# Modulated block: SSD and retention scans, gating, and output projection

A Trainium2 kernel in Tile, and a series of changes to it. Each change is traced through the code, then its result is given.

The kernel projects a modulated, normalised input with float32 weights that `split` cuts into a high and a low `F32R` part, each product being three matmuls in PSUM. `gemm_wide` makes the retention operands per 128-token chunk, and `gemm_pair` makes two 128-channel results from seven weight pieces by a Strassen-like scheme, four of whose operands are sums in `sh` and `sl`. `feed` keeps weight loads and splits ahead of `take`, within the slots of the tags `raw`, `whi` and `wlo`. Convolutions, gates, the scan steps of `s_steps` and `r_steps` and the final `fin` steps are queued by `job` with a time, and `slot`, called between matmuls, issues those whose time has come. The framework derives all semaphores from the order in which the code issues reads and writes, so the job times decide which value a step reads.

## The inputs

The reference program's inputs, by name, type and shape:

~~~text
x_prompt: float32 [1, 128, 1024]
x_sample: float32 [1, 512, 1024]
state_ssd: float32 [1, 1, 2, 16, 128, 64]
state_ret: float32 [1, 1, 2, 8, 64, 128]
c: float32 [1, 1024]
c_ctx: float32 [1024]
w_mod: float32 [1, 1024, 3072]
b_mod: float32 [1, 3072]
norm_pre_w: float32 [1, 1024]
norm_post_w: float32 [1, 1024]
w_in: float32 [1, 1024, 6176]
conv_w: float32 [1, 3, 2048]
conv_b: float32 [1, 2048]
ssd_A_log: float32 [1, 2, 16]
ssd_dt_bias: float32 [1, 2, 16]
ssd_D: float32 [1, 16]
ssd_norm_w: float32 [1, 1024]
ret_decay: float32 [1, 2, 8]
ret_norm_w: float32 [1, 1024]
w_out: float32 [1, 2048, 1024]
~~~

## The kernel

This version passes the check below. Parts that the changes do not touch are left out, as marked.

~~~python
from contextlib import ExitStack
import numpy as np
import concourse.bacc as bacc
import concourse.bass as bass
import concourse.tile as tile
from concourse import mybir
from concourse.bass_utils import run_bass_kernel_spmd
F32 = mybir.dt.float32
F32R = mybir.dt.float32r
AF = mybir.ActivationFunctionType
ALU = mybir.AluOpType
PSUM = bass.MemoryType.PSUM
DRAM = bass.MemoryType.DRAM
P = 128
D = 1024
KT = 8
T = 640
TW = 644
HW = 322
NCK = 5
EPS = 1e-6
Z0, XS0, B0, C0, DT0, Q0, K0, V0, G0 = 0, 1024, 2048, 2560, 3072, 3104, 3616, 4128, 5152
PK_CC, PK_C, PK_NPW, PK_BSH, PK_BSC = 0, 8, 16, 24, 32
PK_CW0, PK_CW1, PK_CW2, PK_CB = 40, 56, 72, 88
PK_SNW, PK_RNW, PK_D, PK_RDP = 104, 112, 120, 128
PK_DTB, PK_AL, PK_RDB = 136, 168, 200
PK_N = 216
CU, CL, CDU, CDL, CPOS, CONE, CTP, CS0 = 0, 128, 256, 384, 512, 640, 768, 784
CN = 784
START = """
# ... lines 31 to 36 left out
def plan():
    want = []
    def load(m, rows, cols, more=None):
        want.append(("load", [(m, rows, cols)] + ([more] if more else [])))
    def pair(a, b):
        lo, hi = list(range(4)), list(range(4, 8))
        a11, a12, a21, a22 = (("w_in", k, [(c, c + P)]) for c in (a, b) for k in (lo, hi))
        load(*a11)
        want.append(("sum", (-1, 1)))
        load(*a21, a22)
        load(*a11, a21)
        load(*a12)
        want.append(("sum", (-4, -1)))
        load(*a22)
    for p in range(4):
        vg = [(a + p * 256, a + p * 256 + 256) for a in (V0, G0)]
        for k in range(KT):
            load("w_in", [k], vg)
        qk = [(Q0 + p * P, Q0 + (p + 1) * P), (K0 + p * P, K0 + (p + 1) * P)]
        if p == 0:
            for k in range(KT):
                load("w_in", [k], qk + [(DT0, DT0 + 32)])
        else:
            for k in range(0, KT, 2):
                load("w_in", [k, k + 1], qk)
            pair(Z0 + (p - 1) * 256, Z0 + (p - 1) * 256 + P)
        pair(B0 + p * P, C0 + p * P)
        pair(XS0 + p * 256, XS0 + p * 256 + P)
    pair(Z0 + 768, Z0 + 768 + P)
    for half, cb in ((1, 0), (1, 2), (0, 0), (0, 2)):
        for k in range(KT):
            load("w_out", [8 * half + k], [(cb * 256, cb * 256 + 512)])
    return want
def sources():
    at, size, order = {}, 0, []
    for kind, of in plan():
        for m, rows, cols in of if kind == "load" else ():
            key = (m, tuple(rows), tuple(cols))
            if key not in at:
                at[key] = size
                size += len(rows) * sum(b - a for a, b in cols)
                order.append((m, rows, cols))
    return at, size, order
def tiled(w, rows, ranges):
    n = len(rows)
    parts = [w[rows[0] * P:(rows[0] + n) * P, a:b].reshape(n, P, b - a) for a, b in ranges]
    return np.concatenate(parts, axis=2).transpose(1, 0, 2)
def constants():
    j = np.arange(P, dtype=np.float32)[:, None]
    i = np.arange(P, dtype=np.float32)[None, :]
    p = np.arange(P)[:, None]
    parts = [
        i >= j, i <= j, np.maximum(i - j, 0), np.maximum(j - i, 0),
# ... lines 90 to 96 left out
    inv = (np.float32(10000.0) ** (-np.arange(0, 32, 2, dtype=np.float32) / np.float32(32))).astype(np.float32)
    row = (tok // 64).astype(np.float32)[:, None] * inv
    col = (tok % 64).astype(np.float32)[:, None] * inv
    cos = np.concatenate([np.cos(row), np.cos(row), np.cos(col), np.cos(col)], axis=1)
    sin = np.concatenate([-np.sin(row), np.sin(row), -np.sin(col), np.sin(col)], axis=1)
    rope = np.stack([cos, sin], axis=1).reshape(4, P, 2, 64).transpose(1, 0, 2, 3)
    return np.ascontiguousarray(cst), idt, np.ascontiguousarray(rope.astype(np.float32))
def body(ctx, tc, io):
    nc = tc.nc
    vec, act, pool, sp, pe = nc.vector, nc.scalar, nc.gpsimd, nc.sync, nc.tensor
    def sb(name, bufs=1, side=None):
        return ctx.enter_context(tc.tile_pool(name=name, bufs=bufs, side=side))
    const = sb("const")
    hp = sb("hp")
    wp = sb("wp")
    pg = ctx.enter_context(tc.tile_pool(name="pg", bufs=5, space=PSUM))
    pi = ctx.enter_context(tc.tile_pool(name="pi", bufs=3, space=PSUM))
    dp = ctx.enter_context(tc.tile_pool(name="dp", bufs=1, space=DRAM))
    last = {}
    def mm(out, a, b, start, stop, big=False, again=False):
        r = pe.matmul(out, lhsT=a, rhs=b, start=start, stop=stop, skip_group_check=again)
        if big:
            last["mm"] = getattr(r, "ins", r)
    def stt(out, in0, s, in1, op0=ALU.mult, op1=ALU.add, eng=vec):
        eng.scalar_tensor_tensor(out=out, in0=in0, scalar=s, in1=in1, op0=op0, op1=op1)
    def tt(out, a, b, op, eng=vec):
        return eng.tensor_tensor(out=out, in0=a, in1=b, op=op)
    def bank(name):
        return pi.tile([P, 512], F32, tag="i", name=name)
    pk = const.tile([P, PK_N], F32, name="pk")
    cst = const.tile([P, CN], F32, name="cst")
    idt = const.tile([P, P + 2], F32, name="idt")
    rope = const.tile([P, 4, 2, 64], F32, name="rope")
    act.dma_start(out=pk, in_=io["pk"])
    act.dma_start(out=idt, in_=io["idt"])
    tl = const.tile([P, 1], F32, name="tl")
    vec.memset(tl, 0.0)
    act.activation(tl, tl, AF.Tanh)
    ident = idt[:, 0:P]
    mU, mL = cst[:, CU:CU + P], cst[:, CL:CL + P]
    ones = cst[:, CONE:CONE + P]
    def pkc(base, n=0):
        return pk[:, base + n:base + n + 1]
    hh = hp.tile([P, KT, TW], F32R, name="hh")
    hl = hp.tile([P, KT, TW], F32R, name="hl")
    want = plan()
    where = sources()[0]
    state = {"ld": 0, "sp": 0, "use": 0}
    pieces, split_of, late = {}, {}, {}
    def load(n):
        kind, of = want[n]
        nk, c = (4, P) if kind == "sum" else (len(of[0][1]), sum(b - a for a, b in of[0][2]))
        raw = pieces[n] = wp.tile([P, nk, c], F32, tag="raw", name="raw", bufs=9)
        for i, (m, rows, cols) in enumerate(of if kind == "load" else ()):
            a = P * where[m, tuple(rows), tuple(cols)]
            src = io["ws"][a:a + P * nk * c].rearrange("(p x) -> p x", p=P)
            out = raw.rearrange("p k c -> p (k c)")
            if i:
                pool.dma_start(out=out, in_=src, accum_op=ALU.add)
            else:
                sp.dma_start(out=out, in_=src)
    def split(n):
        raw = pieces[n]
        for m, d in ((n, (-1, 1)), (n + 4, (-4, -1))):
            if m < len(want) and want[m] == ("sum", d):
                tt(pieces[m], pieces[m + d[0]], pieces[m + d[1]], ALU.add)
        k = n - len(want) + KT
        if k >= 0:
            if not late:
                late["h"] = hp.tile([P, KT, 512], F32R, tag="hh", name="wlh")
                late["l"] = hp.tile([P, KT, 512], F32R, tag="hl", name="wll")
            hi, lo = late["h"][:, k:k + 1], late["l"][:, k:k + 1]
        else:
            hi = wp.tile(list(raw.shape), F32R, tag="whi", name="whi", bufs=4)
            lo = wp.tile(list(raw.shape), F32R, tag="wlo", name="wlo", bufs=4)
        act.copy(hi, raw)
        tt(lo, raw, hi.bitcast(F32), ALU.subtract)
        split_of[n] = (hi, lo)
    def feed():
        first = len(want) - KT
        while state["ld"] < min(len(want), state["sp"] + 8, state["use"] + 11):
            load(state["ld"])
            state["ld"] += 1
        while state["sp"] < min(first, state["ld"], state["use"] + 3):
            split(state["sp"])
            state["sp"] += 1
        if state["use"] > first - KT and first <= state["sp"] < state["ld"]:
            split(state["sp"])
            state["sp"] += 1
    def take():
        feed()
        n = state["use"]
        state["use"] += 1
        pieces.pop(n)
        return split_of.pop(n)
    jobs = []
    clock = {"slot": 0}
    def slot():
        feed()
        clock["slot"] += 1
        while jobs and jobs[0][0] <= clock["slot"]:
            jobs.pop(0)[2]()
    def job(steps, first, last):
        top = max(t for t, _ in steps)
        for n, (t, f) in enumerate(steps):
            jobs.append((first + t * (last - first) / top, len(jobs) + n, f))
        jobs.sort(key=lambda x: x[:2])
    def finish(until):
        while jobs and jobs[0][0] <= until:
            jobs.pop(0)[2]()
    dpl = sb("dpl")
    dt = dpl.tile([P, NCK, 32], F32, name="dt")
    cum = dpl.tile([P, NCK, 32], F32, name="cum")
    dmc = dpl.tile([P, NCK, 16], F32, name="dmc")
    ncf = dpl.tile([P, NCK, 16], F32, name="ncf")
    wt = dpl.tile([P, NCK, 32], F32, name="wt")
    els = dpl.tile([P, 4, 2, 16], F32, name="els")
    lamb = dpl.tile([P, 16], F32, name="lamb")
    lamp = dpl.tile([P, 8], F32, name="lamp")
    rtail = dpl.tile([P, 16], F32, name="rtail")
    rdec = dpl.tile([P, 8], F32, name="rdec")
    nrm = dpl.tile([P, 16], F32, name="nrm")
    mhalf = dpl.tile([P, 16], F32, name="mhalf")
    pool.memset(mhalf, -0.5)
    cumd = dp.tile([NCK, 4, 8, P], F32, name="cumd")
    ecumd = dp.tile([NCK, 4, 8, P], F32, name="ecumd")
    mixd = dp.tile([16, P, T], F32, name="mixd")
    rp = tc.alloc_tile_pool(name="rp", bufs=1, side="right")
    tp = tc.alloc_tile_pool(name="tp", bufs=1, side="right")
    st_ = tc.alloc_tile_pool(name="st", bufs=1, side="right")
    sh = tp.tile([P, 4, 4, HW], F32R, name="sh")
    sl = tp.tile([P, 4, 4, HW], F32R, name="sl")
    rows = {}
    zero = st_.tile([P, KT, 2], F32, name="zero")
# ... lines 231 to 234 left out
    def off(t):
        return t * P + 2 * (t > 0)
    def h_row(kt):
        if kt not in rows:
            r = rows[kt] = st_.tile([P, TW], F32, tag=f"h{min(kt, 4)}", name="h32", bufs=1 if kt < 4 else 2)
            for a in (P, TW - 2):
                pool.memset(r[:, a:a + 2], 0.0)
        return rows[kt]
# ... lines 243 to 256 left out
    def load_wm(kt):
        wm = st_.tile([P, KT, 256], F32, tag="wm", name="wm", bufs=3)
        sp.dma_start(out=wm.rearrange("p k c -> p (k c)"), in_=io["wm"][kt])
        wm_t[kt] = wm
    def load_w(_):
        load(state["ld"])
        state["ld"] += 1
    def split_w(_):
        split(state["sp"])
        state["sp"] += 1
    def load_x(t):
        xt = st_.tile([P, D + 1], F32, tag="x", name="x", bufs=5)
        pool.memset(xt[:, D:], (EPS * D) ** 0.5)
        sp.dma_start(out=xt[:, 0:D], in_=io["x"][t * P:(t + 1) * P, :])
        xs_t.append(xt)
    sc_ = st_.tile([P, KT, 32], F32, name="silc")
    th = st_.tile([P, 16], F32, name="thc")
# ... lines 274 to 277 left out
    bs1 = st_.tile([P, 8], F32, name="bs1")
    vec.tensor_scalar(bs1, pk[:, PK_BSC:PK_BSC + 8], 1.0, None, op0=ALU.add)
    ss = st_.tile([P, NCK], F32, name="ss")
    rs = st_.tile([P, NCK], F32, name="rs")
    junk = sh.rearrange("p k q t -> p (k q t)")[:, 0:D + 1]
    def norm_x(t):
        act.activation(junk, xs_t[t], AF.Square, scale=1.0 / 32, accum_out=ss[:, t:t + 1])
        tt(rs[:, t:t + 1], ss[:, t:t + 1], mhalf[:, 0:1], ALU.pow, eng=pool)
        scale_x(t, slice(0, P), vec)
    def scale_x(t, q, eng):
        eng.tensor_scalar(xs_t[t][:, q], xs_t[t][:, q], rs[:, t:t + 1], None, op0=ALU.mult)
    mods = {}
    wz = st_.tile([P, P], mybir.dt.bfloat16, name="wz")
    pool.memset(wz, 0.0)
    def warm(n):
        wps = bank("warm")
        for _ in range(4 * n):
            mm(wps[:, 0:P], wz, wz, True, True)
    def mod_a(kt):
        m = bank("mod")
        wm = wm_t.pop(kt)
        for k in range(KT):
            g = 32 * (k % 4)
            mm(m[g:g + 32, 0:256], sc_[:, k, :], wm[:, k, :], k < 4, k >= 4)
        ms = st_.tile([P, 256], F32, tag="ms", name="ms", bufs=2)
        vec.tensor_copy(ms, m[:, 0:256])
        mods[kt] = (m, ms)
    ash_t, h_last = {}, {}
    def mod_b(kt):
        m, ms = mods.pop(kt)
        mm(m[:, 256:258], ms[:, 0:P], idt[:, P:P + 2], True, True)
        mm(m[:, 258:260], ms[:, P:256], idt[:, P:P + 2], True, True)
        ash = ash_t[kt] = st_.tile([P, 4], F32, tag="ash", name="ash", bufs=3)
        vec.tensor_scalar(ash[:, 0:2], m[:, 256:258], pkc(PK_BSH, kt), None, op0=ALU.add)
        vec.tensor_scalar(ash[:, 2:4], m[:, 258:260], bs1[:, kt:kt + 1], pkc(PK_NPW, kt), op0=ALU.add, op1=ALU.mult)
# ... lines 313 to 328 left out
    def rest_x(t):
        with tc.issue_after(h_last[t]):
            scale_x(t, slice(P, D), vec)
    def gemm0(kt, t):
        wh, wl = split_of[kt]
        s = slice(off(t), off(t) + P)
        mm(acc[t], hh[:, kt, s], wh[:, 0], kt == 0, False)
        mm(acc[t], hh[:, kt, s], wl[:, 0], False, False)
        mm(acc[t], hl[:, kt, s], wh[:, 0], False, kt == KT - 1)
    acc = [pg.tile([P, 512], F32, tag="g", name="acc0") for _ in range(5)]
# ... lines 339 to 358 left out
    R = {}
    def r_tile(p, n):
        shape = dict(qk=[P, NCK, 4, 64]).get(n, [P, NCK, 256])
        R.setdefault(p, {})[n] = rp.tile(shape, F32, tag="r" + n, name="r" + n)
    def ev_v(p, t, ps):
        act.copy(R[p]["v"][:, t], ps)
    def ev_g(p, t, ps):
        th = rp.tile([P, 256], F32, tag="th", name="th", bufs=1)
        act.activation(th, ps, AF.Tanh, scale=0.5)
        stt(R[p]["zg"][:, t], th, 1.0, ps, ALU.add, ALU.mult)
    def ev_qk(p, t, ps):
        if p == 0:
            act.copy(dtr[:, t], ps[:, 256:288])
        act.copy(R[p]["qk"][:, t], ps[:, 0:256].rearrange("p (h d) -> p h d", h=4))
    def rotate(p, t):
        def f():
            x = R[p]["qk"][:, t]
            ta = rp.tile([P, 4, 64], F32, tag="ta", name="ta", bufs=1)
            tb = rp.tile([P, 4, 64], F32, tag="tb", name="tb", bufs=1)
# ... lines 378 to 386 left out
    r_tile(0, "v")
    r_tile(0, "zg")
    for t in range(NCK):
        ev_v(0, t, acc[t][:, 0:256])
# ... lines 391 to 394 left out
    for n in range(KT):
        pieces.pop(n)
        split_of.pop(n)
    sp_ = tc.alloc_tile_pool(name="sp", bufs=1, side="left")
    dw = tc.alloc_tile_pool(name="dw", bufs=1, side="right")
    sqacc = sp_.tile([P, TW], F32, name="sqacc")
    dtr = dw.tile([P, NCK, 32], F32, name="dtr")
    us = [sp_.tile([P, TW + 2], F32, name=f"u{n}") for n in range(4)]
    for u in us:
        for a in (0, TW + 1):
            pool.memset(u[:, a:a + 1], 0.0)
    turn = {"u": 0}
    def gemm_wide(xh, xl, ev, at, n=512, nk=1):
        ps = [pg.tile([P, 512], F32, tag="g", name="gw") for _ in range(NCK)]
        for kt in range(KT):
            if kt % nk == 0:
                wh, wl = take()
            for t in range(NCK):
                s = slice(at(t), at(t) + P)
                mm(ps[t][:, 0:n], xh[:, kt, s], wh[:, kt % nk], kt == 0, False)
                mm(ps[t][:, 0:n], xh[:, kt, s], wl[:, kt % nk], False, False)
                mm(ps[t][:, 0:n], xl[:, kt, s], wh[:, kt % nk], False, kt == KT - 1, big=True)
                if kt == KT - 1:
                    ev(t, ps[t])
                if (kt * NCK + t) % (2 if n == 512 else 4) == 1:
                    slot()
    def gemm_r(p):
        if p:
            r_tile(p, "v")
            r_tile(p, "zg")
            def ev(t, ps):
                ev_v(p, t, ps[:, 0:256])
                ev_g(p, t, ps[:, 256:512])
            gemm_wide(hh, hl, ev, off)
        r_tile(p, "qk")
        gemm_wide(hh, hl, lambda t, ps: ev_qk(p, t, ps), off, *((288, 1) if p == 0 else (256, 2)))
        job([(t, rotate(p, t)) for t in range(1, NCK)], clock["slot"] + 0.5, clock["slot"] + (2 if p == 0 else 5))
    S = {}
    def gemm_pair():
        ua, ub = (us[(turn["u"] + e) % 4] for e in range(2))
        turn["u"] += 2
        a0, a1, b0, b1 = (u[:, 1 + h * HW:1 + (h + 1) * HW] for u in (ua, ub) for h in range(2))
        X, V, Y, Z = (pg.tile([P, 512], F32, tag="g", name="gc")[:, 0:HW] for _ in range(4))
        def half(h, k):
            return lambda i: (hh[:, k + i, h * HW:(h + 1) * HW], hl[:, k + i, h * HW:(h + 1) * HW])
        def sm(q):
            return lambda i: (sh[:, i, q], sl[:, i, q])
        steps = [
            (X, half(0, 0), True, lambda: act.copy(a1, X)),
            (V, sm(0), True, lambda: tt(b0, V, a1, ALU.add)),
            (Y, sm(1), True, lambda: tt(b1, Y, b0, ALU.add)),
            (Z, sm(3), True, lambda: tt(b1, Z, b1, ALU.subtract)),
            (X, half(0, 4), False, lambda: act.copy(a0, X)),
            (Y, half(1, 4), False, lambda: tt(a1, Y, b0, ALU.add)),
            (Z, sm(2), False, lambda: tt(b0, Z, b0, ALU.subtract)),
        ]
        for n, (ps, of, first, then) in enumerate(steps):
            wh, wl = take()
            for i in range(4):
                xh, xl = of(i)
                mm(ps, wh[:, i], xh, first and i == 0, False, again=True)
                mm(ps, wh[:, i], xl, False, False, again=True)
                mm(ps, wl[:, i], xh, False, i == 3, big=True, again=True)
                if i == 3 and then:
                    then()
                if i == 3 or (i == 1 and n < 5):
                    slot()
        return ua, ub
    def conv(ct, u, out):
        th = u[:, 1:TW + 1]
        def a():
            act.activation(out, th, AF.Identity, bias=cw[:, 48 + ct:49 + ct], scale=cw[:, 16 + ct:17 + ct])
        def b():
            stt(out, u[:, 0:TW], cw[:, ct:ct + 1], out)
            stt(out, u[:, 2:TW + 2], cw[:, 32 + ct:33 + ct], out)
            act.activation(th, out, AF.Tanh)
        def c():
            stt(out, th, 1.0, out, ALU.add, ALU.mult)
        return a, b, c
    def later(x, y, n):
        m = len(x)
        job([(k + e * 0.5, z[k]) for e, z in enumerate((x, y)) for k in range(m)], clock["slot"] + 0.5, clock["slot"] + n)
    cw = dpl.tile([P, 64], F32, name="cw")
    vec.tensor_scalar(cw, pk[:, PK_CW0:PK_CW0 + 64], 0.5, None, op0=ALU.mult)
    def gemm_s(g):
        d = S[g] = dict(xs=[], zg=[])
        ua, ub = gemm_pair()
        d["B"], d["C"] = (sp_.tile([P, TW], F32, tag=n, name=n) for n in "BC")
        later(conv(8 + g, ua, d["B"]), conv(12 + g, ub, d["C"]), 9)
        u = gemm_pair()
        d["xs"] = [sp_.tile([P, TW], F32, tag=f"xs{e}", name="xs") for e in range(2)]
        later(*(conv(2 * g + e, u[e], d["xs"][e]) for e in range(2)), 4.2)
    def gemm_z(g):
        u = gemm_pair()
        def gate(z, th):
            return (lambda: act.activation(th, z, AF.Tanh, scale=0.5), lambda: stt(z, th, 1.0, z, ALU.add, ALU.mult))
        S[g]["zg"] = [u[e][:, 1:TW + 1] for e in range(2)]
        later(*(gate(S[g]["zg"][e], sp_.tile([P, TW], F32, tag="BC"[e], name="thz")) for e in range(2)), 3.5)
    def dt_steps():
        tmp = {}
        def t_(name, shape=(P, NCK, 32)):
            tmp[name] = dw.tile(list(shape), F32, name=name)
            return tmp[name]
        def a():
            bias = pk[:, PK_DTB:PK_DTB + 32].unsqueeze(1).to_broadcast([P, NCK, 32])
            na = t_("na", (P, 32))
            act.activation(na, pk[:, PK_AL:PK_AL + 32], AF.Exp)
            vec.tensor_scalar(na, na, -1.0, None, op0=ALU.mult)
            tt(dtr, dtr, bias, ALU.add)
            y, s, s2 = t_("y"), t_("s"), t_("s2")
            act.activation(y, dtr, AF.Abs)
            act.activation(y, y, AF.Exp, scale=-1.0)
            vec.tensor_scalar(s, y, 2.0, None, op0=ALU.add)
            vec.reciprocal(s, s)
            tt(s, y, s, ALU.mult)
            tt(s2, s, s, ALU.mult)
            vec.tensor_scalar(y, s2, 2.0 / 17, 2.0 / 15, op0=ALU.mult, op1=ALU.add)
            for n in (13, 11, 9, 7, 5, 3, 1):
                tt(y, y, s2, ALU.mult)
                vec.tensor_scalar(y, y, 2.0 / n, None, op0=ALU.add)
            tt(y, y, s, ALU.mult)
            stt(dt, dtr, 0.0, y, ALU.max, ALU.add)
            la = s2
            tt(la, dt, na.unsqueeze(1).to_broadcast([P, NCK, 32]), ALU.mult)
        def b():
            la = tmp["s2"]
            ps = bank("cums")
            ps2 = bank("cums2")
            la2 = la.rearrange("p c h -> p (c h)")
            mm(ps[:, 0:160], mU, la2, True, True)
            mm(ps[:, 160:320], mL, la2, True, True)
            mm(ps2[:, 0:160], ones, la2, True, True)
            pf = ps[:, 0:160].rearrange("p (c h) -> p c h", c=NCK)
            sf = ps[:, 160:320].rearrange("p (c h) -> p c h", c=NCK)
            vec.tensor_copy(cum[:, :, 0:16], pf[:, :, 0:16])
            vec.tensor_copy(cum[:, :, 16:32], sf[:, :, 16:32])
            tl = tmp["y"]
            tt(tl[:, :, 0:16], sf[:, :, 0:16], la[:, :, 0:16], ALU.subtract)
            tt(tl[:, :, 16:32], pf[:, :, 16:32], la[:, :, 16:32], ALU.subtract)
            act.activation(tl, tl, AF.Exp)
            tt(wt, tl, dt, ALU.mult)
            for q in range(1, 4):
                for d, cc in ((0, q), (1, 5 - q)):
                    act.activation(els[:, q, d], ps2[:, cc * 32 + 16 * d:cc * 32 + 16 * d + 16], AF.Exp)
            tt(dmc, cum[:, :, 0:16], cum[:, :, 16:32], ALU.subtract)
            vec.tensor_scalar(ncf, cum[:, :, 0:16], -1.0, None, op0=ALU.mult)
        def c():
            ps = bank("cumT")
            pm = dw.tile([P, NCK, 4, 2, 2, 2], F32, name="pm")
            for e in range(2):
                for d in range(2):
                    vec.tensor_copy(
                        pm[:, :, :, e, d],
                        cum[:, :, 16 * d:16 * d + 16].rearrange("p c (g q e) -> p c g q e", g=4, e=2)[:, :, :, :, e])
            ps2 = bank("cumT2")
            for t in range(NCK):
                o = ps[0:32, t * P:(t + 1) * P] if t < 4 else ps2[0:32, 0:P]
                pe.transpose(o, pm[:, t].rearrange("p g e d q -> p (g e d q)"), ident)
            ct = dw.tile([32, T], F32, name="ct")
            ce = dw.tile([32, T], F32, name="ce")
            vec.tensor_copy(ct[:, 0:512], ps[0:32, :])
            vec.tensor_copy(ct[:, 512:T], ps2[0:32, 0:P])
            act.activation(ce, ct, AF.Exp)
            sp.dma_start(out=cumd.rearrange("c g r i -> (g r) c i"), in_=ct.rearrange("p (c i) -> p c i", c=NCK))
            sp.dma_start(out=ecumd.rearrange("c g r i -> (g r) c i"), in_=ce.rearrange("p (c i) -> p c i", c=NCK))
            dw.release()
# ... lines 561 to 572 left out
    qzs = [rp.tile([P, 2, P], F32, name=f"qz{n}") for n in range(2)]
    for qz in qzs:
        pool.memset(qz, 0.0)
    def r_steps(p):
        steps = []
        L = {}
        n0 = 2 * p
        rw = {}
        def tables():
            if p == 0:
                ret_tables()
            rw[0] = tc.alloc_tile_pool(name="rw", bufs=1, side="left")
            dr = L["D"] = rw[0].tile([P, 2, P], F32, tag="Dr", name="Dr")
            dc = L["dec"] = rw[0].tile([P, 2, P], F32, tag="dc", name="dc")
            tm = rw[0].tile([P, P], F32, tag="tm", name="tm")
# ... lines 588 to 594 left out
        def kws():
            r = R[p]
            L["kw"] = {}
            L["SC"] = {c: rw[0].tile([P, 2, P], F32, tag=f"SC{c}", name="SC") for c in range(1, 5)}
            for dr_, c in ((0, 1), (1, 4)):
                sp.dma_start(
                    out=L["SC"][c][64 * dr_:64 * dr_ + 64].rearrange("p h v -> p (h v)"),
                    in_=io["s_ret"][dr_, :, n0 * P:(n0 + 2) * P],
                )
        def kw(c):
            def f():
                r = R[p]
                t = L["kw"][c] = rw[0].tile([P, 2, 2, 64], F32, tag="kw", name="kw", bufs=4)
                w = rtail.rearrange("p (d n) -> p n d", d=2)[:, n0:n0 + 2]
                tt(t, r["qk"][:, c, 2:4].unsqueeze(2).to_broadcast([P, 2, 2, 64]),
                   w.unsqueeze(3).to_broadcast([P, 2, 2, 64]), ALU.mult)
            return f
        def st_mm(ps, cs):
            r = R[p]
            o = ps[:, 0:256 * len(cs)].rearrange("p (c h v) -> p c h v", c=len(cs), h=2)
            for n, c in enumerate(cs):
                for h in range(2):
                    mm(o[:, n, h], L["kw"][c][:, h].rearrange("p d e -> p (d e)"), r["v"][:, c, h * P:(h + 1) * P],
                       True, True)
            return o
        def st0():
            ps = bank("rs0")
            o = st_mm(ps, [0])[:, 0]
            so = rw[0].tile([P, 2, P], F32, tag="yc", name="so", bufs=2)
            act.copy(so, o)
            for d in range(2):
                sp.dma_start(out=io["n_ret"][d, :, n0 * P:(n0 + 2) * P],
                             in_=so[64 * d:64 * d + 64].rearrange("p h v -> p (h v)"))
# ... lines 628 to 641 left out
        def y0(c):
            def f():
# ... lines 644 to 648 left out
                kt_ = rw[0].tile([P, P], F32, tag="kt", name="kt", bufs=2)
# ... lines 650 to 654 left out
                if c:
                    qd = L["qd", c] = rw[0].tile([P, 2, P], F32, tag="qd", name="qd", bufs=3)
# ... lines 657 to 660 left out
        def y1(c):
            def f():
                kt_, qz = L.pop(("qk", c))
                m = L["m", c] = rw[0].tile([P, 2, P], F32, tag="rm", name="rm", bufs=2)
                ps = bank("rg")
                mm(ps[:, 0:256], kt_, qz.rearrange("p h i -> p (h i)"), True, True)
                tt(m, ps[:, 0:256].rearrange("p (h i) -> p h i", h=2), L["D"], ALU.mult)
                if c:
                    tt(L["qd", c], L["qd", c], L["dec"], ALU.mult)
            return f
        def y2(c):
            def f():
# ... lines 673 to 676 left out
                for h in range(2):
                    mm(o[:, h], m[:, h], r["v"][:, c, h * P:(h + 1) * P], True, c == 0)
                    if c:
                        mm(o[:, h], L["qd", c][:, h], L["SC"][c][:, h], False, True)
                sm = rw[0].tile([P, 8], F32, tag="sm", name="sm", bufs=2)
                yc = L["yc", c] = rw[0].tile([P, 2, P], F32, tag="yc", name="yc", bufs=2)
                jk = rw[0].tile([P, P], F32, tag="tm", name="jk")
                vec.tensor_reduce(sm[:, 0:2], o, axis=mybir.AxisListType.X, op=ALU.add)
                stt(yc, sm[:, 0:2].unsqueeze(2).to_broadcast([P, 2, P]), -1.0 / P, o)
                for h in range(2):
                    act.activation(jk, yc[:, h], AF.Square, scale=P ** -0.5, accum_out=sm[:, 2 + h:3 + h])
                pool.tensor_scalar(sm[:, 4:6], sm[:, 2:4], EPS, None, op0=ALU.add)
                tt(sm[:, 6:8], sm[:, 4:6], mhalf[:, 0:2], ALU.pow, eng=pool)
                L["sm", c] = sm
            return f
        def y3(c):
            def f():
                yc, sm = L.pop(("yc", c)), L.pop(("sm", c))
                for h in range(2):
                    stt(yc[:, h], yc[:, h], sm[:, 6 + h:7 + h], R[p]["zg"][:, c, h * P:(h + 1) * P], ALU.mult, ALU.mult)
                ps = bank("rz")
                with tc.issue_after(last["mm"]):
                    for h in range(2):
                        pe.transpose(ps[:, h * P:(h + 1) * P], yc[:, h], ident)
                mix = rw[0].tile([P, 2, P], F32, tag="rmix", name="rmix", bufs=2)
                act.copy(mix, ps[:, 0:256].rearrange("p (h i) -> p h i", h=2))
                sp.dma_start(out=mixd[8 + n0:10 + n0, :, c * P:(c + 1) * P].rearrange("h p i -> p h i"), in_=mix)
                if c == NCK - 1:
# ... lines 705 to 712 left out
    def s_steps(g):
        L = {}
        h0 = 4 * g
        sw = {}
        def init():
            sw[0] = tc.alloc_tile_pool(name="sw", bufs=1, side="left")
            L["tok"] = sw[0].tile([P, NCK, 3, P], F32, tag="tok", name="tok")
            L["S"] = {s: sw[0].tile([P, 2, 256], F32, tag=f"S{s}", name="Sst") for s in range(1, 5)}
            sp.dma_start(out=L["S"][1].rearrange("p d c -> p (d c)"), in_=io["s_ssd"][g])
        def tr(c):
            def f():
                d = S[g]
                ps = bank("st")
                o = ps[:, 0:384].rearrange("p (n i) -> p n i", n=3)
                s = slice(off(c), off(c) + P)
                for n, src in enumerate((d["xs"][0], d["xs"][1], d["B"])):
                    pe.transpose(o[:, n], src[:, s], ident)
                act.copy(L["tok"][:, c], o)
            return f
        def xw(c, dr_):
            t = sw[0].tile([P, 4, 64], F32, tag="xw", name="xw", bufs=4)
            tt(t, L["tok"][:, c, 0:2].rearrange("p a (h d) -> p (a h) d", h=2),
               wt[:, c, 16 * dr_ + h0:16 * dr_ + h0 + 4].unsqueeze(2).to_broadcast([P, 4, 64]), ALU.mult)
            return t
        def xws(s):
            def f():
                L["xw", s] = (xw(s, 0), xw(5 - s if s else 0, 1))
            return f
        def st(s):
            def f():
                xf, xb = L.pop(("xw", s))
                cb = 5 - s if s else 0
                ps = bank("ss")
                mm(ps[:, 0:256], L["tok"][:, s, 2], xf.rearrange("p h d -> p (h d)"), True, True)
                mm(ps[:, 256:512], L["tok"][:, cb, 2], xb.rearrange("p h d -> p (h d)"), True, True)
                if s == 0:
                    so = sw[0].tile([P, 512], F32, tag="m", name="sso", bufs=2)
                    act.copy(so, ps)
                    for d in range(2):
                        sp.dma_start(out=io["n_ssd"][d, :, h0 * 64:(h0 + 4) * 64], in_=so[:, d * 256:(d + 1) * 256])
# ... lines 753 to 758 left out
        def ld(c):
            def f():
                cf = L["cf", c] = sw[0].tile([P, 2, 2, 2, P], F32, tag="cf", name="cf", bufs=2)
                sp.dma_start(out=cf.rearrange("p e d q i -> p (e d q i)"),
                             in_=cumd[c, g].rearrange("r i -> (r i)").partition_broadcast(P))
            return f
        def lde(c):
            def f():
                ef = L["ef", c] = sw[0].tile([P, 2, 2, P], F32, tag="ef", name="ef", bufs=2)
                for e in range(2):
                    sp.dma_start(out=ef[64 * e:64 * e + 64].rearrange("p d q i -> p (d q i)"),
                                 in_=ecumd[c, g, 4 * e:4 * e + 4].rearrange("r i -> (r i)").partition_broadcast(64))
            return f
        heads = [(e, q, h0 + 2 * q + e) for e in range(2) for q in range(2)]
        def c0(c):
            def f():
                cf = L["cf", c]
                for e, q, h in heads:
                    act.activation(cf[:, e, 1, q], cf[:, e, 1, q], AF.Identity, bias=dmc[:, c, h:h + 1])
                tt(cf[:, :, 0], cf[:, :, 1], cf[:, :, 0], ALU.min)
                for e, q, h in heads:
                    act.activation(cf[:, e, 0, q], cf[:, e, 0, q], AF.Exp, bias=ncf[:, c, h:h + 1])
            return f
        def c1(c):
            def f():
                d = S[g]
                s = slice(off(c), off(c) + P)
                ps = bank("sg")
                mm(ps[:, 0:P], d["B"][:, s], d["C"][:, s], True, True)
                gu = sw[0].tile([P, 2, P], F32, tag="gu", name="gu", bufs=2)
                tt(gu, ps[:, 0:P].unsqueeze(1).to_broadcast([P, 2, P]),
# ... lines 790 to 800 left out
                m = L["m", c] = sw[0].tile([P, 2, 2, P], F32, tag="m", name="m", bufs=2)
                cf = L.pop(("cf", c))
                for e, q, h in heads:
                    act.activation(m[:, e, q], gu[:, 0], AF.Copy, scale=dt[:, c, h:h + 1])
                    act.activation(cf[:, e, 1, q], gu[:, 1], AF.Copy, scale=dt[:, c, 16 + h:17 + h])
                tt(m, m, cf[:, :, 1], ALU.add)
                tt(m, m, cf[:, :, 0], ALU.mult)
            return f
        def c2(*cs):
            def f():
                ps = bank("sy")
                for n, c in enumerate(cs):
                    m = L.pop(("m", c))
                    for q in range(2):
                        for e in range(2):
                            a = n * 256 + q * P
                            mm(ps[64 * e:64 * e + 64, a:a + P], L["tok"][:, c, q, 64 * e:64 * e + 64], m[:, e, q],
                               True, True)
                for n, c in enumerate(cs):
                    o = ps[:, n * 256:(n + 1) * 256].rearrange("p (e i) -> p e i", e=2)
                    if c:
# ... lines 822 to 824 left out
                    for e in range(2):
                        y = S[g]["xs"][e][:, off(c):off(c) + P]
                        stt(y, y, pkc(PK_D, 2 * g + e), o[:, e])
                if 4 in cs:
                    sw[0].release()
            return f
        def fin(e):
            def f():
                d = S[g]
                y, z = d["xs"][e], d["zg"][e]
                tt(y, y, z, ALU.mult)
                sp.dma_start(out=mixd[2 * g + e, :, 0:P], in_=y[:, 0:P])
                sp.dma_start(out=mixd[2 * g + e, :, P:T], in_=y[:, P + 2:T + 2])
                if g == 0 and e == 0:
                    act.activation(sqacc, y, AF.Square)
                else:
                    act.activation(z, y, AF.Square)
                    tt(sqacc, sqacc, z, ALU.add)
            return f
        timed = [(0, init), (0, ld(0)), (0.1, ld(1)), (0.1, lde(1)), (0.1, lde(2))]
        for n, c in enumerate((0, 1, 4, 2, 3)):
            timed.append((4.75 + n * 0.45, tr(c)))
        timed += [(5.5, xws(0)), (6.5, xws(1)), (7.5, st(1)), (8.5, st(0)), (8.25, xws(2)), (10.25, st(2)), (8.75, xws(3)), (12.75, st(3))]
        at = (7.75, 13.75, 24.5, 25.5, 33.75)
        for c in range(NCK):
            timed += [(at[c] - 0.75, c0(c)), (at[c], c1(c))]
            if c in (1, 3, 4):
                timed.append((at[c] + 4.75, c2(*((c,) if c == 4 else (c - 1, c)))))
            if c >= 2:
                timed.append((at[c - 2] + 0.1, ld(c)))
            if c >= 3:
                timed.append((at[c - 2] + 6.1, lde(c)))
        return timed, [(0, fin(0)), (1, fin(1))]
    job(dt_steps(), 10.5, 22)
    job(r_steps(0), 12.5, 33)
    gemm_r(0)
    gemm_s(0)
    for g in range(1, 4):
        n = clock["slot"]
        a, b = s_steps(g - 1)
        job(a, n + 1, n + 36)
        gemm_r(g)
        job(r_steps(g), n + 37, n + 65.5)
        gemm_z(g - 1)
        job(b, n + 47, n + 49)
        gemm_s(g)
    n = clock["slot"]
    a, b = s_steps(3)
    job(a, n, n + 36)
    job(b, n + 36.5, n + 37.5)
    gemm_z(3)
    tp.release()
    rp.release()
    op = tc.alloc_tile_pool(name="op", bufs=1, side="right")
    o1 = op.tile([P, NCK, D], F32, name="o1")
    gw = op.tile([P, 2, D], F32, name="gw")
    def gate_steps():
        brow = {}
        def rows():
            brow["sel"] = op.tile([P, 2, P], F32R, name="selr")
            sel = op.tile([P, 2, P], F32, name="sel32")
            sp.dma_start(out=sel.rearrange("p c i -> p (c i)"), in_=io["cst"][:, CS0:CS0 + 2 * P])
            act.copy(brow["sel"], sel)
            brow["th"] = th = op.tile([P, 16], F32, name="thg")
            sg = brow["s"] = op.tile([P, KT, 32], F32, name="silg")
            act.activation(th, pk[:, PK_CC:PK_CC + 16], AF.Tanh, scale=0.5)
            vec.memset(sg, 0.0)
            stt(th, th, 1.0, pk[:, PK_CC:PK_CC + 16], ALU.add, ALU.mult)
            vec.tensor_scalar(sg[:, :, 0:2], th.rearrange("p (c k) -> p k c", c=2), 0.5, None, op0=ALU.mult)
        def ldg(cb):
            def f():
                wm = brow["w", cb] = op.tile([P, KT, 256], F32, tag="wg", name="wg")
                sp.dma_start(out=wm.rearrange("p k c -> p (k c)"), in_=io["wg"][cb])
                for n, k in enumerate(("gbias", "npost")):
                    brow[n, cb] = op.tile([P, 256], F32, tag=k, name=k)
                    sp.dma_start(out=brow[n, cb], in_=io[k][cb * 256:(cb + 1) * 256].partition_broadcast(P))
            return f
        def ga(cb):
            def f():
                wm = brow.pop(("w", cb))
                m = bank("gm")
                for k in range(KT):
                    q = 32 * (k % 4)
                    mm(m[q:q + 32, 0:256], brow["s"][:, k, :], wm[:, k, :], k < 4, k >= 4)
                ms = brow["ms", cb] = op.tile([P, 2, 256], F32R, tag="msg", name="msg")
                act.copy(ms[:, 0], m[:, 0:256])
                tt(ms[:, 1], m[:, 0:256], ms[:, 0].bitcast(F32), ALU.subtract)
            return f
        def gb(cb):
            def f():
                ms = brow.pop(("ms", cb))
                m = bank("gb")
                for c in range(2):
                    for k in range(2):
                        mm(m[:, c * 256:(c + 1) * 256], brow["sel"][:, c], ms[:, k], k == 0, k == 1)
                s = slice(cb * 256, (cb + 1) * 256)
                for c in range(2):
                    tt(gw[:, c, s], m[:, c * 256:(c + 1) * 256], brow[0, cb], ALU.add)
                    tt(gw[:, c, s], gw[:, c, s], brow[1, cb], ALU.mult)
            return f
# ... lines 925 to 931 left out
    def load_mix(half, th_, tl_, mp):
        def f(kt):
            def g_():
                raw = mp.tile([P, T], F32, tag="raw", name="mraw", bufs=3)
                sp.dma_start(out=raw, in_=mixd[8 * half + kt])
                w = nrm[:, 8 * half + kt:8 * half + kt + 1]
                act.activation(th_[:, kt], raw, AF.Copy, scale=w)
                stt(tl_[:, kt], raw, w, th_[:, kt].bitcast(F32), ALU.mult, ALU.subtract)
            return g_
        return f
    mrh = hp.tile([P, KT, T], F32R, tag="hh", name="mrh")
    mrl = hp.tile([P, KT, T], F32R, tag="hl", name="mrl")
# ... lines 944 to 946 left out
    def gemm_out(xh, xl, ev):
        ws = [take() for _ in range(KT)]
        for t in range(NCK):
            s = slice(t * P, (t + 1) * P)
            for a, n in ((0, 512),) if t < NCK - 1 else ((0, 256), (256, 256)):
                ps = pg.tile([P, 512], F32, tag="g", name="go")[:, 0:n]
# ... lines 953 to 958 left out
    rsd = dpl.tile([P, NCK], F32, name="rsd")
    ms_ = {}
    def ssd_done():
# ... lines 962 to 968 left out
        ms_["p"] = tc.alloc_tile_pool(name="fp", bufs=1, side="left")
        ms_["h"] = ms_["p"].tile([P, KT, T], F32R, name="msh")
        ms_["l"] = ms_["p"].tile([P, KT, T], F32R, name="msl")
# ... lines 972 to 980 left out
    def out_row(t):
        x, f = xr.pop(t)
        tt(f[:, 6:7], f[:, 5:6], mhalf[:, 0:1], ALU.pow, eng=pool)
        with tc.issue_after(last["fin"]):
            for a, b in ((0, 512), (512, 1024)) if t < NCK - 1 else ((0, 512), (512, 768), (768, 1024)):
                q = slice(a, b)
                stt(x[:, q], o1[:, t, q], f[:, 6:7], x[:, q])
                sp.dma_start(out=io["y"][t * P:(t + 1) * P, q], in_=x[:, q])
    fs = fp.tile([P, NCK, 8], F32, name="fs")
    def ev_last(t, a, n, ps):
# ... lines 991 to 993 left out
        if a == 0:
            xr[t] = (fp.tile([P, D], F32, tag="xr", name="xr", bufs=5), f)
            sp.dma_start(out=xr[t][0], in_=io["x"][t * P:(t + 1) * P, :])
        stt(o, ps, rsd[:, t:t + 1], o)
        jk = fp.tile([P, 512], F32, tag="fj", name="fj", bufs=2)[:, 0:n]
# ... lines 999 to 1015 left out
_SHAPES = dict(y=(T, D), n_ssd=(2, P, 1024), n_ret=(2, 64, 1024))
# ... lines 1017 to 1029 left out
def kernel(**inputs):
# ... lines 1031 to 1049 left out
    io = {k: nc.dram_tensor(k, v.shape, mybir.dt.from_np(v.dtype), kind="ExternalInput").ap() for k, v in arrays.items()}
    for k, s in _SHAPES.items():
        io[k] = nc.dram_tensor(k, s, F32, kind="ExternalOutput").ap()
# ... lines 1053 to 1061 left out
~~~

## The check

Each version is built for the chip and then run in the instruction-level simulator with its race detector on. The run must end, and the outputs must be finite and agree with the reference within bounds. A version can fail by a data race (a PSUM bank conflict among them), a semaphore race, a deadlock, NaN or inf, wrong values, a read of memory that it has not written, or a refusal by the build. The simulator fills memory that was never written with NaN and refuses most reads of bytes that still belong to an earlier tile. Tile gives a tile its slot at its first write; tiles of one tag take their slots in the order in which the code first writes them, while other ready work may be reordered; a deadlock over slots is found when the kernel is built.

## Change 1, to the kernel above

~~~diff
--- before.py
+++ after.py
@@ -856,7 +856,7 @@
                 timed.append((at[c - 2] + 6.1, lde(c)))
         return timed, [(0, fin(0)), (1, fin(1))]
     job(dt_steps(), 10.5, 22)
-    job(r_steps(0), 12.5, 33)
+    job(r_steps(0), 12, 33)
     gemm_r(0)
     gemm_s(0)
     for g in range(1, 4):
@@ -866,7 +866,7 @@
         gemm_r(g)
         job(r_steps(g), n + 37, n + 65.5)
         gemm_z(g - 1)
-        job(b, n + 47, n + 49)
+        job(b, n + 42.5, n + 43.5)
         gemm_s(g)
     n = clock["slot"]
     a, b = s_steps(3)
~~~

The change starts the `r_steps(0)` job half a slot earlier, at 12, and moves the two `fin` steps of each loop round from `n + 47`–`n + 49` to `n + 42.5`–`n + 43.5`. Two things are to be checked: whether every `r_steps(0)` read of `R[0]["qk"]` is issued after `rotate` has finished that chunk, and whether each `fin(e)` is issued after `gate`'s closing `stt` on `zg[e]`.

`gemm_r(0)` has ten slots, so `rotate` for chunks 1 to 4 stands at 10.875, 11.25, 11.625 and 12. Any offset-0 step of `r_steps(0)` now also stands at 12, ahead of `rotate(0, 4)` because it was queued first. `kws` reads no `qk`; `kw(c)` does, at an offset that is not printed. The other place decides.

In a round that starts at slot n, `gemm_r(g)` takes 20 + 10 slots and `gemm_z(g - 1)` takes 12, so the gate is queued at n + 42. `later` spreads offsets 0, 0.5, 1 and 1.5 up to n + 45.5: tanh at n + 42.5 and n + 43.5, the closing `stt` at n + 44.5 and n + 45.5. `fin(0)` and `fin(1)` now stand at n + 42.5 and n + 43.5, two slots before the `stt` of their own `e`.

`tt(y, y, z, ALU.mult)` is therefore issued while `z` still holds the raw `gemm_pair` result. The factor 1 + tanh is missing from the `mixd` rows of groups 0 to 2, and the outputs made from them are wrong.

Verdict: it gives wrong values.

Result: the version gave wrong values.

~~~text
output 0 (1, 128, 1024): relative error 2.330e-01 (under 2e-2 is asked for); farthest at (0, 16, 526): 1.341515302658081 for -1.4294726848602295
output 1 (1, 512, 1024): relative error 2.307e-01 (under 2e-2 is asked for); farthest at (0, 112, 625): -3.9102437496185303 for -0.18212294578552246
output 2 (1, 1, 2, 16, 128, 64): relative error 5.170e-06 (under 2e-2 is asked for); farthest at (0, 0, 1, 10, 98, 23): 4.936349391937256 for 4.936385631561279
output 3 (1, 1, 2, 8, 64, 128): relative error 1.167e-06 (under 2e-2 is asked for); farthest at (0, 0, 0, 2, 60, 75): -15.989265441894531 for -15.989325523376465
~~~

## Change 2, to the kernel above

~~~diff
--- before.py
+++ after.py
@@ -42,9 +42,9 @@
         lo, hi = list(range(4)), list(range(4, 8))
         a11, a12, a21, a22 = (("w_in", k, [(c, c + P)]) for c in (a, b) for k in (lo, hi))
         load(*a11)
-        want.append(("sum", (-1, 1)))
+        want.append(("sum", (-1, 2)))
+        load(*a11, a21)
         load(*a21, a22)
-        load(*a11, a21)
         load(*a12)
         want.append(("sum", (-4, -1)))
         load(*a22)
@@ -146,7 +146,7 @@
     def load(n):
         kind, of = want[n]
         nk, c = (4, P) if kind == "sum" else (len(of[0][1]), sum(b - a for a, b in of[0][2]))
-        raw = pieces[n] = wp.tile([P, nk, c], F32, tag="raw", name="raw", bufs=9)
+        raw = pieces[n] = wp.tile([P, nk, c], F32, tag="raw", name="raw", bufs=8)
         for i, (m, rows, cols) in enumerate(of if kind == "load" else ()):
             a = P * where[m, tuple(rows), tuple(cols)]
             src = io["ws"][a:a + P * nk * c].rearrange("(p x) -> p x", p=P)
@@ -157,7 +157,7 @@
                 sp.dma_start(out=out, in_=src)
     def split(n):
         raw = pieces[n]
-        for m, d in ((n, (-1, 1)), (n + 4, (-4, -1))):
+        for m, d in ((n, (-1, 2)), (n + 4, (-4, -1))):
             if m < len(want) and want[m] == ("sum", d):
                 tt(pieces[m], pieces[m + d[0]], pieces[m + d[1]], ALU.add)
         k = n - len(want) + KT
@@ -434,18 +434,19 @@
         ua, ub = (us[(turn["u"] + e) % 4] for e in range(2))
         turn["u"] += 2
         a0, a1, b0, b1 = (u[:, 1 + h * HW:1 + (h + 1) * HW] for u in (ua, ub) for h in range(2))
-        X, V, Y, Z = (pg.tile([P, 512], F32, tag="g", name="gc")[:, 0:HW] for _ in range(4))
+        s1 = sp_.tile([P, HW], F32, tag="s1", name="s1", bufs=2)
+        X, Y, Z = (pg.tile([P, 512], F32, tag="g", name="gc")[:, 0:HW] for _ in range(3))
         def half(h, k):
             return lambda i: (hh[:, k + i, h * HW:(h + 1) * HW], hl[:, k + i, h * HW:(h + 1) * HW])
         def sm(q):
             return lambda i: (sh[:, i, q], sl[:, i, q])
         steps = [
-            (X, half(0, 0), True, lambda: act.copy(a1, X)),
-            (V, sm(0), True, lambda: tt(b0, V, a1, ALU.add)),
-            (Y, sm(1), True, lambda: tt(b1, Y, b0, ALU.add)),
-            (Z, sm(3), True, lambda: tt(b1, Z, b1, ALU.subtract)),
+            (X, half(0, 0), True, lambda: act.copy(s1, X)),
+            (Y, sm(0), True, lambda: tt(b0, Y, s1, ALU.add)),
+            (Z, sm(3), True, None),
+            (Y, sm(1), False, lambda: (tt(b1, Y, s1, ALU.add), tt(b1, Z, b1, ALU.subtract))),
             (X, half(0, 4), False, lambda: act.copy(a0, X)),
-            (Y, half(1, 4), False, lambda: tt(a1, Y, b0, ALU.add)),
+            (Y, half(1, 4), False, lambda: tt(a1, Y, s1, ALU.add)),
             (Z, sm(2), False, lambda: tt(b0, Z, b0, ALU.subtract)),
         ]
         for n, (ps, of, first, then) in enumerate(steps):
@@ -478,8 +479,8 @@
     vec.tensor_scalar(cw, pk[:, PK_CW0:PK_CW0 + 64], 0.5, None, op0=ALU.mult)
     def gemm_s(g):
         d = S[g] = dict(xs=[], zg=[])
+        d["B"], d["C"] = (sp_.tile([P, TW], F32, tag=n, name=n) for n in "BC")
         ua, ub = gemm_pair()
-        d["B"], d["C"] = (sp_.tile([P, TW], F32, tag=n, name=n) for n in "BC")
         later(conv(8 + g, ua, d["B"]), conv(12 + g, ub, d["C"]), 9)
         u = gemm_pair()
         d["xs"] = [sp_.tile([P, TW], F32, tag=f"xs{e}", name="xs") for e in range(2)]
~~~

The change reorders each `pair` of weight pieces, folds `V` into `Y` with a new `s1` copy, cuts `raw` to eight buffers and moves the `B`/`C` `tile()` calls. Two things are to be checked: whether eight `raw` slots cover all pieces live when `split` first writes a sum tile, and whether the running sums in `Y` and `Z`, with `s1`, give the former `b0`, `b1` and `a1`.

Let n be the first sum of a pair. `feed` loads up to `state["sp"] + 8`, so when `split(n)` runs, pieces up to n + 7 are issued. Written and still unsplit are n + 1, n + 2, n + 3, n + 5, n + 6 and, unless it is the next pair's unwritten sum, n + 7; n - 1 is kept for the sum, and n + 4 is itself an unwritten sum. That makes at most seven, so a slot is left for n. The same `tt` is the last reader of n - 1, whose slot then serves n + 4. Elsewhere `feed` leaves at most eight pieces unsplit.

Sum n adds n - 1 and n + 2, which is `a11` and `a21` + `a22` in the new order. Call the products X0, V, Y1, W. `Y` holds V, then V + Y1, then V + Y1 + W; with `s1` = X0 these give the former `b0`, the sum that `Z` is reduced by, and `a1`. `Z` starts with `sm(3)` and its weights `a11` + `a21`. The Trainium skill, page "PSUM — Partial Sum Buffer", allows a synchronised read in mid-group. `B` and `C` get slots only at `conv`'s first write, so their moved `tile()` calls alter nothing.

Verdict: it passes the check.

Result: the version passed the check.

## Change 3, on top of change 2

~~~diff
--- before.py
+++ after.py
@@ -42,9 +42,9 @@
         lo, hi = list(range(4)), list(range(4, 8))
         a11, a12, a21, a22 = (("w_in", k, [(c, c + P)]) for c in (a, b) for k in (lo, hi))
         load(*a11)
-        want.append(("sum", (-1, 2)))
+        want.append(("sum", (-1, 1)))
+        load(*a21, a22)
         load(*a11, a21)
-        load(*a21, a22)
         load(*a12)
         want.append(("sum", (-4, -1)))
         load(*a22)
@@ -146,7 +146,7 @@
     def load(n):
         kind, of = want[n]
         nk, c = (4, P) if kind == "sum" else (len(of[0][1]), sum(b - a for a, b in of[0][2]))
-        raw = pieces[n] = wp.tile([P, nk, c], F32, tag="raw", name="raw", bufs=8)
+        raw = pieces[n] = wp.tile([P, nk, c], F32, tag="raw", name="raw", bufs=9)
         for i, (m, rows, cols) in enumerate(of if kind == "load" else ()):
             a = P * where[m, tuple(rows), tuple(cols)]
             src = io["ws"][a:a + P * nk * c].rearrange("(p x) -> p x", p=P)
@@ -157,7 +157,7 @@
                 sp.dma_start(out=out, in_=src)
     def split(n):
         raw = pieces[n]
-        for m, d in ((n, (-1, 2)), (n + 4, (-4, -1))):
+        for m, d in ((n, (-1, 1)), (n + 4, (-4, -1))):
             if m < len(want) and want[m] == ("sum", d):
                 tt(pieces[m], pieces[m + d[0]], pieces[m + d[1]], ALU.add)
         k = n - len(want) + KT
@@ -479,8 +479,8 @@
     vec.tensor_scalar(cw, pk[:, PK_CW0:PK_CW0 + 64], 0.5, None, op0=ALU.mult)
     def gemm_s(g):
         d = S[g] = dict(xs=[], zg=[])
+        ua, ub = gemm_pair()
         d["B"], d["C"] = (sp_.tile([P, TW], F32, tag=n, name=n) for n in "BC")
-        ua, ub = gemm_pair()
         later(conv(8 + g, ua, d["B"]), conv(12 + g, ub, d["C"]), 9)
         u = gemm_pair()
         d["xs"] = [sp_.tile([P, TW], F32, tag=f"xs{e}", name="xs") for e in range(2)]
~~~

The change restores the earlier piece order and sum offsets in `pair` and `split`, nine `raw` buffers and the later `B`/`C` `tile()` calls, and keeps the `gemm_pair` steps with `s1`. Two things are to be checked: whether each `("sum", ...)` entry adds the pieces its offsets are meant to name, and whether each `take()` in `gemm_pair` returns the weights that belong to that step's `sm` or `half` operand.

With the restored order, a pair is piece 0 `a11`, 1 a sum, 2 `a21` + `a22`, 3 `a11` + `a21`, 4 `a12`, 5 a sum, 6 `a22`. `split` on piece 1 matches `("sum", (-1, 1))` and adds pieces 0 and 2, that is `a11` + `a21` + `a22`. It then matches `(-4, -1)` for piece 5 and adds pieces 1 and 4. Both sums hold what they are meant to hold.

`take()` hands pieces out strictly in this order, one per entry of `steps`. The third entry is `(Z, sm(3), True, None)` and receives piece 2, `a21` + `a22`. The fourth is `Y` with `sm(1)` and receives piece 3, `a11` + `a21`. In the version it starts from, `sm(3)` meets `a11` + `a21` and `sm(1)` meets `a21` + `a22`, so the two weight pieces are exchanged.

`Z` is wrong from its first product and `Y` from its second. `b1` and `a1` take the wrong `Y`, `b0` and `b1` the wrong `Z`; only `a0`, made from `X`, stays right. Every `B`, `C`, `xs` and `zg` of the SSD path is built from these halves and carries wrong values.

Verdict: it gives wrong values.

Result: the version gave wrong values.

~~~text
output 0 (1, 128, 1024): relative error 4.234e-01 (under 2e-2 is asked for); farthest at (0, 16, 756): 1.4617304801940918 for -4.496966361999512
output 1 (1, 512, 1024): relative error 4.496e-01 (under 2e-2 is asked for); farthest at (0, 342, 625): -2.0573692321777344 for 4.064455986022949
output 2 (1, 1, 2, 16, 128, 64): relative error 6.256e-01 (under 2e-2 is asked for); farthest at (0, 0, 1, 10, 98, 61): 2.8431735038757324 for 0.6763835549354553
output 3 (1, 1, 2, 8, 64, 128): relative error 1.167e-06 (under 2e-2 is asked for); farthest at (0, 0, 0, 2, 60, 75): -15.989265441894531 for -15.989325523376465
~~~

## Change 4, to the kernel above

~~~diff
--- before.py
+++ after.py
@@ -461,35 +461,32 @@
                     slot()
         return ua, ub
     def conv(ct, u, out):
+        act.activation(out, u[:, 1:TW + 1], AF.Identity, bias=cw[:, 48 + ct:49 + ct], scale=cw[:, 16 + ct:17 + ct])
+        stt(out, u[:, 0:TW], cw[:, ct:ct + 1], out)
+        stt(out, u[:, 2:TW + 2], cw[:, 32 + ct:33 + ct], out)
         th = u[:, 1:TW + 1]
-        def a():
-            act.activation(out, th, AF.Identity, bias=cw[:, 48 + ct:49 + ct], scale=cw[:, 16 + ct:17 + ct])
-        def b():
-            stt(out, u[:, 0:TW], cw[:, ct:ct + 1], out)
-            stt(out, u[:, 2:TW + 2], cw[:, 32 + ct:33 + ct], out)
-            act.activation(th, out, AF.Tanh)
-        def c():
-            stt(out, th, 1.0, out, ALU.add, ALU.mult)
-        return a, b, c
-    def later(x, y, n):
-        m = len(x)
-        job([(k + e * 0.5, z[k]) for e, z in enumerate((x, y)) for k in range(m)], clock["slot"] + 0.5, clock["slot"] + n)
+        act.activation(th, out, AF.Tanh)
+        stt(out, th, 1.0, out, ALU.add, ALU.mult)
     cw = dpl.tile([P, 64], F32, name="cw")
     vec.tensor_scalar(cw, pk[:, PK_CW0:PK_CW0 + 64], 0.5, None, op0=ALU.mult)
     def gemm_s(g):
         d = S[g] = dict(xs=[], zg=[])
+        d["B"], d["C"] = (sp_.tile([P, TW], F32, tag=n, name=n) for n in "BC")
         ua, ub = gemm_pair()
-        d["B"], d["C"] = (sp_.tile([P, TW], F32, tag=n, name=n) for n in "BC")
-        later(conv(8 + g, ua, d["B"]), conv(12 + g, ub, d["C"]), 9)
+        conv(8 + g, ua, d["B"])
+        conv(12 + g, ub, d["C"])
         u = gemm_pair()
-        d["xs"] = [sp_.tile([P, TW], F32, tag=f"xs{e}", name="xs") for e in range(2)]
-        later(*(conv(2 * g + e, u[e], d["xs"][e]) for e in range(2)), 4.2)
+        for e in range(2):
+            d["xs"].append(sp_.tile([P, TW], F32, tag=f"xs{e}", name="xs"))
+            conv(2 * g + e, u[e], d["xs"][e])
     def gemm_z(g):
         u = gemm_pair()
-        def gate(z, th):
-            return (lambda: act.activation(th, z, AF.Tanh, scale=0.5), lambda: stt(z, th, 1.0, z, ALU.add, ALU.mult))
-        S[g]["zg"] = [u[e][:, 1:TW + 1] for e in range(2)]
-        later(*(gate(S[g]["zg"][e], sp_.tile([P, TW], F32, tag="BC"[e], name="thz")) for e in range(2)), 3.5)
+        for e in range(2):
+            z = u[e][:, 1:TW + 1]
+            th = us[(turn["u"] + e) % 4][:, 1:TW + 1]
+            act.activation(th, z, AF.Tanh, scale=0.5)
+            stt(z, th, 1.0, z, ALU.add, ALU.mult)
+            S[g]["zg"].append(z)
     def dt_steps():
         tmp = {}
         def t_(name, shape=(P, NCK, 32)):
~~~

The change issues the `conv` and gate operations directly after each `gemm_pair` instead of as jobs, and puts the gate's tanh in the other two `us` tiles. Two things are to be checked: whether `us[(turn["u"] + e) % 4]` holds nothing still needed when `gemm_z` writes `th` there, and whether the `us` tile behind each `zg[e]` stays unwritten until `fin(e)` has read it.

`gemm_pair` advances `turn["u"]` by 2, so consecutive pairs alternate between `us[0]`, `us[1]` and `us[2]`, `us[3]`. After `gemm_z`, `us[(turn["u"] + e) % 4]` names the tiles of the pair before it, the `xs` pair of `gemm_s`. `conv` now issues all its operations directly after that pair, and its result lies in `d["xs"]`. Those tiles hold nothing that is read again, and the gate's closing `stt` is issued before the next pair writes them. Both gate operations touch only columns 1 to `TW`, so the zero edge columns remain.

`zg[e]` lies in the other two tiles. With n the slot at the start of a round, `gemm_r(g)` spends 30 slots and `gemm_z` 12, so `gemm_s(g)` begins at n + 42. Its first pair uses the scratch tiles and covers slots n + 43 to n + 54. `fin(0)` and `fin(1)` are issued at n + 47 and n + 49, inside that pair. Only the second pair, after n + 54, writes the tiles behind `zg`, and the framework makes those writes wait for `fin`. `gemm_z(3)` is the last pair of all, so no later pair overwrites the last `zg`.

Verdict: it passes the check.

Result: the version passed the check.

## Change 5, on top of change 2

~~~diff
--- before.py
+++ after.py
@@ -146,7 +146,7 @@
     def load(n):
         kind, of = want[n]
         nk, c = (4, P) if kind == "sum" else (len(of[0][1]), sum(b - a for a, b in of[0][2]))
-        raw = pieces[n] = wp.tile([P, nk, c], F32, tag="raw", name="raw", bufs=8)
+        raw = pieces[n] = wp.tile([P, nk, c], F32, tag="raw", name="raw", bufs=9)
         for i, (m, rows, cols) in enumerate(of if kind == "load" else ()):
             a = P * where[m, tuple(rows), tuple(cols)]
             src = io["ws"][a:a + P * nk * c].rearrange("(p x) -> p x", p=P)
@@ -484,13 +484,13 @@
         later(conv(8 + g, ua, d["B"]), conv(12 + g, ub, d["C"]), 9)
         u = gemm_pair()
         d["xs"] = [sp_.tile([P, TW], F32, tag=f"xs{e}", name="xs") for e in range(2)]
-        later(*(conv(2 * g + e, u[e], d["xs"][e]) for e in range(2)), 4.2)
+        later(*(conv(2 * g + e, u[e], d["xs"][e]) for e in range(2)), 8)
     def gemm_z(g):
         u = gemm_pair()
         def gate(z, th):
             return (lambda: act.activation(th, z, AF.Tanh, scale=0.5), lambda: stt(z, th, 1.0, z, ALU.add, ALU.mult))
         S[g]["zg"] = [u[e][:, 1:TW + 1] for e in range(2)]
-        later(*(gate(S[g]["zg"][e], sp_.tile([P, TW], F32, tag="BC"[e], name="thz")) for e in range(2)), 3.5)
+        later(*(gate(S[g]["zg"][e], us[(turn["u"] + e) % 4][:, 1:TW + 1]) for e in range(2)), 4)
     def dt_steps():
         tmp = {}
         def t_(name, shape=(P, NCK, 32)):
@@ -731,7 +731,7 @@
                 act.copy(L["tok"][:, c], o)
             return f
         def xw(c, dr_):
-            t = sw[0].tile([P, 4, 64], F32, tag="xw", name="xw", bufs=4)
+            t = sw[0].tile([P, 4, 64], F32, tag="xw", name="xw", bufs=2)
             tt(t, L["tok"][:, c, 0:2].rearrange("p a (h d) -> p (a h) d", h=2),
                wt[:, c, 16 * dr_ + h0:16 * dr_ + h0 + 4].unsqueeze(2).to_broadcast([P, 4, 64]), ALU.mult)
             return t
~~~

The change sets `raw` to nine buffers and `xw` to two, spreads the `xs` convolution jobs over 8 slots, and moves the gate's scratch to `us` with a 4-slot span. Two things are to be checked: whether two `xw` slots suffice for the order in which `xws` and `st` are issued, and whether `conv`'s last step on both `xs` tiles is issued before `tr` reads them.

`xws(0)`, at offset 5.5, writes two `xw` tiles and fills both slots. `xws(1)` follows at 6.5, `st(1)` at 7.5 and `st(0)` at 8.5. Only the matmuls of `st(0)` read the two tiles, so the first tile of `xws(1)` waits with 0 of 2 slots free until `st(0)` has run.

`st(0)` writes a `bank("ss")` of tag `"i"`. The bank of `st(1)`, of the same tag, comes earlier in the code and must be written first. Its first write is `mm(ps[:, 0:256], L["tok"][:, s, 2], xf...)`, and `xf` is the waiting tile. So `xws(1)` waits for `st(0)`, `st(0)` for `st(1)`, and `st(1)` for `xws(1)`.

The second place is a fault too. The last `conv` steps stand at n + 6.5 and n + 8, while `tr(0)` stands at n + 1 + 4.75 · 35/38.5, about n + 5.3, and reads unfinished `xs`. Also, the gate's last `stt`, four slots on, reads scratch that the next pair's `b0` has overwritten. Both would spoil values only in a run; the slot circle stops the build first.

Verdict: it deadlocks.

Result: the version deadlocked.

~~~text
DeadlockException: Deadlock detected!
Tile xw_1726 (needed by I-1727, InstTensorTensor from kernel.py::123) is waiting for a slot of tag 'xw' (without tag= or offset=, a tile's tag is its name) of pool 'sw' (bufs=2); all of that tag's slots are held by xw_1704, xw_1706.
Tile cf_1784 (needed by I-1785, InstDMACopy from kernel.py::763) is waiting for a slot of tag 'cf' (without tag= or offset=, a tile's tag is its name) of pool 'sw' (bufs=2); all of that tag's slots are held by cf_1635, cf_1645.
Tile ef_1968 (needed by I-1969, InstDMACopy from kernel.py::770) is waiting for a slot of tag 'ef' (without tag= or offset=, a tile's tag is its name) of pool 'sw' (bufs=2); all of that tag's slots are held by ef_1647, ef_1650.
[cut]
~~~

## Change 6, to the kernel above

~~~diff
--- before.py
+++ after.py
@@ -483,7 +483,7 @@
         later(conv(8 + g, ua, d["B"]), conv(12 + g, ub, d["C"]), 9)
         u = gemm_pair()
         d["xs"] = [sp_.tile([P, TW], F32, tag=f"xs{e}", name="xs") for e in range(2)]
-        later(*(conv(2 * g + e, u[e], d["xs"][e]) for e in range(2)), 4.2)
+        later(*(conv(2 * g + e, u[e], d["xs"][e]) for e in range(2)), 8)
     def gemm_z(g):
         u = gemm_pair()
         def gate(z, th):
~~~

The change spreads the job steps of the two `xs` convolutions in `gemm_s` until 8 slots after the second `gemm_pair`, where they ended at 4.2. Two things are to be checked: whether the `us` tiles that these `conv` steps use stay unwritten by a later `gemm_pair` until the last step is issued, and whether that last step on both `xs` tiles is issued before `tr` reads them.

`gemm_pair` alternates between two halves of `us`. Let the second pair of `gemm_s(g)` end at slot n. The next pair, in `gemm_z(g)`, writes the other two tiles. The pair after that comes a further 12 slots on, and for groups 0 to 2 the 30 slots of `gemm_r` lie before both. The `conv` steps end at n + 8, so their `us` tiles are not overwritten.

`later` gives the six steps offsets 0 to 2.5, now 3 slots per unit from n + 0.5. The closing `stt(out, th, 1.0, out, ALU.add, ALU.mult)` stands at n + 6.5 for `xs[0]` and n + 8 for `xs[1]`. The next round queues `s_steps` from n + 1 to n + 36 with a largest offset of 38.5. `tr(0)`, at 4.75, lands at n + 1 + 4.75 · 35/38.5, about n + 5.3, and all five `tr` steps land before n + 7. For group 3, queued from n, `tr(0)` stands at about n + 4.4.

So `tr(0)` copies both `xs` tiles into `L["tok"]` before the factor 1 + tanh is applied, and for `xs[1]` all five chunks are taken too early. The states and `c2` outputs built from `tok` are wrong.

Verdict: it gives wrong values.

Result: the version gave wrong values.

~~~text
output 0 (1, 128, 1024): relative error 1.380e-01 (under 2e-2 is asked for); farthest at (0, 88, 748): -3.2630059719085693 for -5.64047384262085
output 1 (1, 512, 1024): relative error 1.355e-01 (under 2e-2 is asked for); farthest at (0, 47, 416): 1.4875582456588745 for -1.023606538772583
output 2 (1, 1, 2, 16, 128, 64): relative error 6.521e-01 (under 2e-2 is asked for); farthest at (0, 0, 1, 10, 98, 23): 2.493037462234497 for 4.936385631561279
output 3 (1, 1, 2, 8, 64, 128): relative error 1.167e-06 (under 2e-2 is asked for); farthest at (0, 0, 0, 2, 60, 75): -15.989265441894531 for -15.989325523376465
~~~
